# Hybrid conv and RWKV layer, gated FFN, sliding-window attention, gated FFN

A Trainium2 kernel in Tile, and a series of changes to it. Each change is traced through the code, then its result is given.

The kernel keeps activations feature-major and runs the large projections in `gemm`, which takes weights and activations split into F32R high and low parts and sums three products in an `acc_ps` bank. Weight blocks are streamed by `Weights` through the `raw`, `hi` and `lo` pools, while much of the rest of the work (RWKV chunks, convolutions, evictions, attention) is written as Python generators in `bg`. `step_bg` interleaves these generators between matmuls according to `may_step`, an estimate of engine times, and `drain` forces them to their end. Names in `held`, the `ev` and `toks` dictionaries and the `evicts` list limit how many generators use a shared tag or bank at once. Each engine takes its instructions in the order in which they are issued, and data dependencies and slot reuse become waits between engines.

## The inputs

The reference program's inputs, by name, type and shape:

~~~text
x: float32 [1, 256, 2048]
meta_tokens: float32 [16, 2048]
g_pre_mix: float32 [2048]
w_in: float32 [2048, 6592]
conv_w: float32 [3, 1024]
mu_rwkv: float32 [3520]
w_decay_up: float32 [96, 1024]
w0: float32 [1024]
a_up: float32 [96, 1024]
a0: float32 [1024]
g_up: float32 [256, 1024]
k_k: float32 [1024]
k_a: float32 [1024]
r_k: float32 [16, 64]
ln_x_w: float32 [1024]
ln_x_b: float32 [1024]
w_out: float32 [2048, 2048]
g_post_mix: float32 [2048]
g_pre_ffn: float32 [2048]
w_gate_up: float32 [2048, 11264]
conv_ffn: float32 [3, 5632]
w_down: float32 [5632, 2048]
g_post_ffn: float32 [2048]
rel_bias_table_2: float32 [32, 32]
hgrn_lb_logits_2: float32 [1, 2048]
norm_g_2: float32 [1, 4, 2048]
ffn_w_up_2: float32 [1, 2048, 11264]
ffn_conv_2: float32 [1, 3, 11264]
ffn_w_down_2: float32 [1, 5632, 2048]
swa_w_in_2: float32 [1, 2048, 3072]
swa_w_out_2: float32 [1, 2048, 2048]
swa_sinks_2: float32 [1, 32]
diff_w_in_2: float32 [0, 2048, 6144]
diff_w_out_2: float32 [0, 2048, 2048]
diff_lambda_2: float32 [0, 4, 64]
diff_subln_g_2: float32 [0, 128]
hgrn_w_in_2: float32 [0, 2048, 8192]
hgrn_w_out_2: float32 [0, 2048, 2048]
hgrn_norm_g_2: float32 [0, 128]
dsa_w_in_2: float32 [0, 2048, 4176]
dsa_w_out_2: float32 [0, 2048, 2048]
~~~

## The kernel

This version passes the check below. Parts that the changes do not touch are left out, as marked.

~~~python
import math
from contextlib import ExitStack
import numpy as np
import concourse.bass as bass
import concourse.tile as tile
from concourse import mybir
from concourse._compat import with_exitstack
F32 = mybir.dt.float32
F32R = mybir.dt.float32r
AF = mybir.ActivationFunctionType
ALU = mybir.AluOpType
AX = mybir.AxisListType
PSUM = bass.MemoryType.PSUM
DRAM = bass.MemoryType.DRAM
P = 128
D = 2048
KB = D // P
SEQ = 256
META = 16
T = SEQ + META
T0 = 14
NT = T - T0
TC = T - 12
DFF = 5632
FB = DFF // P
CW = 1024
RW = 1024
RMS_EPS = 1e-6
GN_EPS = 64e-5
DECAY = math.exp(-0.5)
CH = 64
NCK = 5
NH = 32
LN_SHIFT = 16
PARTS = [(0, 12), (12, 12), (24, 12), (36, 8)]
UK = 2
LOOK = 2.5
STEPS = ("v", "a", "g", "pe", "pe2")
TABLE_TANH = "exp_and_others"
TABLE_LN = "natural_log_exp_and_others"
TABLE_SILU = "silu_and_others"
class Plan:
    def __init__(self):
        self.pe = 0.0
        self.ready = None
class Meter:
    def __init__(self, eng, fixed, per, plan):
        self._eng, self._fixed, self._per, self._plan = eng, fixed, per, plan
        self.t = 0.0
    def __getattr__(self, name):
        f = getattr(self._eng, name)
        plan = self._plan
        def call(o, *args, **kw):
            n = 1
            for s in o.shape[1:]:
                n *= s
            cost = self._fixed + self._per * n * (6.0 if name == "reciprocal" else 1.0)
            pe = name in ("matmul", "transpose")
            t = max(plan.pe if pe else self.t, plan.pe if plan.ready is None else plan.ready) + cost
            if pe:
                plan.pe = t
            else:
                self.t = t
            if plan.ready is not None:
# ... lines 65 to 67 left out
class Weights:
# ... lines 69 to 85 left out
    def load_to(self, j):
        while self.n_load < min(len(self.loads), j):
            w, col, ncols, k0, nk = self.loads[self.n_load]
            t = self.raw_pool.tile([P, nk * ncols], F32, tag="raw", name="raw")
            v = t.rearrange("p (k c) -> p k c", c=ncols)
            self.nc.sync.dma_start(v, w[k0 * P:(k0 + nk) * P, col:col + ncols].rearrange("(k p) c -> p k c", p=P))
            self.raw[self.n_load] = t
            self.n_load += 1
    def ensure(self, u, ahead=0):
        n = len(self.units) - 1
        while self.n_split <= min(u + ahead, n):
# ... lines 97 to 100 left out
            hi = self.hi_pool.tile([P, nk * ncols], F32R, tag="hi", name="hi")
# ... lines 102 to 108 left out
    def finish(self, keep):
        while len(self.pending) > keep:
            s, raw, hi = self.pending.pop(0)
            lo = self.lo_pool.tile(list(hi.shape), F32R, tag="lo", name="lo")
            self.dve.tensor_tensor(lo, raw, hi.bitcast(F32), op=ALU.subtract)
            self.lo[s] = lo.rearrange("p (k c) -> p k c", c=self.units[s][4])
@with_exitstack
def kernel_body(ctx, tc, a, out):
    nc = tc.nc
    ctx.enter_context(tc.manual_schedule())
    ctx.enter_context(nc.allow_non_contiguous_dma(reason="weight blocks, small relayouts"))
    pln = Plan()
    V = Meter(nc.vector, 0.07, 1.04e-3, pln)
    A = Meter(nc.scalar, 0.14, 0.84e-3, pln)
    G = Meter(nc.gpsimd, 0.19, 2.0e-3, pln)
    PEM = Meter(nc.tensor, 0.01, 1.67e-3, pln)
    mm = PEM.matmul
    transpose = PEM.transpose
    w_in = a["w_in"]
    w_out = a["w_out"]
    w_gu = a["w_gate_up"]
    w_dn = a["w_down"]
    s_in = a["swa_w_in_2"][0]
    s_out = a["swa_w_out_2"][0]
    f_up = a["ffn_w_up_2"][0]
    f_dn = a["ffn_w_down_2"][0]
    RC = 3 * CW
    def plan_cols(w, cols, k0=0, nk=KB, ncols=256):
        return [(w, c, ncols, k0, nk) for c in cols]
    order = [("R", 0), ("R", 1), ("C", 0), ("C", 1), ("R", 2), ("R", 3), ("C", 2), ("C", 3)]
    plan1 = [(w_in, RC + 3072, 192, 0, KB), (w_in, RC + 3264, 256, 0, KB)]
    for kind, jj in order:
        if kind == "R":
            plan1 += plan_cols(w_in, [RC + s * RW + jj * 256 for s in (1, 0, 2)])
        else:
            plan1 += plan_cols(w_in, [s * CW + jj * 256 for s in (1, 2, 0)])
    plan1 += plan_cols(w_out, (0,), 0, 6) + plan_cols(w_out, (0,), 6, 2) + plan_cols(w_out, range(256, D, 256), 0, 8)
# ... lines 146 to 164 left out
    def pool(stack, name, bufs, side=None, **kw):
        return stack.enter_context(tc.tile_pool(name=name, bufs=bufs, side=side, reuse_waits="tile", **kw))
# ... lines 167 to 169 left out
    mixp = pool(mixs, "mixp", 1, side="right")
    cst = pool(ctx, "cst", 1)
    xs = pool(ctx, "xs", 1)
    hpool = pool(ctx, "hpool", 1)
    dram = ctx.enter_context(tc.tile_pool(name="dscr", bufs=1, space=DRAM))
    acc_ps = ctx.enter_context(tc.tile_pool(name="accps", bufs=4, space=PSUM))
    bg_ps = ctx.enter_context(tc.tile_pool(name="bgps", bufs=4, space=PSUM))
    cur = {"W": Weights(nc, A, V, w1p, plan1, 3, 6, 4), "e": 0, "table": None}
    bg = []
    ready = {}
    bank_free = [0.0] * 4
    bank_user = [None] * 4
    nbank = [0]
    running = [None]
    def step(g):
        saved, caller, n0 = pln.ready, running[0], nbank[0]
        pln.ready, running[0] = ready.get(g, pln.pe), g
        out = None
        try:
            out = next(g)
        except StopIteration:
            bg.remove(g)
        ready[g], wants[g] = pln.ready, out
        for i in range(4):
            if bank_user[i] is g:
                bank_free[i], bank_user[i] = pln.ready, None
        for i in range(n0, nbank[0]):
            bank_free[i % 4], bank_user[i % 4] = 1e9 if g in bg else pln.ready, g
        pln.ready, running[0] = saved, caller
        if saved is not None:
            pln.ready = max(saved, ready[g])
        return out
    wants = {}
    engines = {"v": V, "a": A, "g": G}
    def may_step(g):
        w = wants.get(g)
        r = ready.get(g, 0.0)
        if w in held:
            return False
        if w in ("pe", "pe2"):
            return max([r] + [bank_free[(nbank[0] + i) % 4] for i in range(1 + (w == "pe2"))]) <= pln.pe
        e = engines.get(w)
        if e is None:
            return r <= pln.pe
        return r <= max(e.t, pln.pe) and e.t <= pln.pe + LOOK
    def step_bg():
        again = True
        while again:
            again = False
            for g in list(bg):
                if g in bg and may_step(g):
                    step(g)
                    again = again or wants[g] in STEPS
    def par(*fs):
        r0 = r1 = pln.ready
        for f in fs:
            pln.ready = r0
            f()
            r1 = r1 if r1 is None else max(r1, pln.ready)
        pln.ready = r1
    held = {}
    def hold(name):
        while name in held:
            yield name
        held[name] = running[0]
    def step_through(g):
        out = step(g) if g in bg else "v"
        while out in held:
            out = step(held[out])
        if out is None and g in bg:
            for o in [o for o in bg if o is not g]:
                if o in bg and wants.get(o) not in held:
                    step(o)
    def drain(*gs):
        while any(g in bg for g in gs):
            for g in gs:
                step_through(g)
    def bps(name="bg"):
        nbank[0] += 1
        return bg_ps.tile([P, 512], F32, tag="bg", name=name)
    evicts = []
    def evict(g):
        bg.insert(sum(e in bg for e in evicts), g)
        ready[g] = pln.pe + 0.1
        evicts.append(g)
    def gemm(widths, rhs_h, rhs_l, N, ps=None, start=True, stop=True, stagger=None, force=None):
        W, e = cur["W"], cur["e"]
        cur["e"] += 1
        u0, u1 = W.starts[e], W.starts[e + 1]
        k0 = W.units[u0][2]
        kl = W.units[u1 - 1][2] + W.units[u1 - 1][3] - 1
        if ps is None:
            while len(evicts) > 1:
                drain(evicts.pop(0))
            ps = [acc_ps.tile([P, 512], F32, tag="acc", name="acc") for _ in widths]
        cbs = []
        c0 = 0
        for m, pt in zip(widths, ps):
            cbs.append((c0, m, pt))
            c0 += m
        def run(u, some, last=None):
            _, _, uk0, unk, _ = W.units[u]
            for k in range(unk):
                kb = uk0 + k
                st = start and kb == k0
                sp = stop and kb == kl
                for c0, m, pt in some:
                    nc.tensor.matmul(pt[:m, :N], W.hi[u][:, k, c0:c0 + m], rhs_h(kb), start=st, stop=False)
                    nc.tensor.matmul(pt[:m, :N], W.lo[u][:, k, c0:c0 + m], rhs_h(kb), start=False, stop=False)
                pln.pe += 2 * (N / 2400.0 + 0.0025) * len(some)
                step_bg()
                for c0, m, pt in some:
                    nc.tensor.matmul(pt[:m, :N], W.hi[u][:, k, c0:c0 + m], rhs_l(kb), start=False, stop=sp)
                pln.pe += (N / 2400.0 + 0.0025) * len(some)
                if k == unk - 1:
                    W.ensure(u, W.ahead + 1 if last is None else min(last - u, W.ahead + 1))
                step_bg()
        if stagger:
            W.ensure(u1 - 1)
            for u in range(u0, u1):
                run(u, cbs[:1], u0 + W.ahead + 1)
            stagger[0](ps[0])
            for u in range(u0, u1):
                if u == u1 - 1:
                    stagger[1]()
                run(u, cbs[1:])
        else:
            for u in range(u0, u1):
                W.ensure(u)
                run(u, cbs)
                if force in bg:
                    step(force)
        for u in range(u0, u1):
            del W.hi[u], W.lo[u]
        return ps
    def need(name):
        if cur["table"] != name:
            nc.scalar.preload_act_table_set(name)
            cur["table"] = name
    def tanh(o, i, **kw):
        need(TABLE_TANH)
        A.activation(o, i, AF.Tanh, **kw)
    def ln_exp(o, i, scale, bias=None):
        need(TABLE_LN)
        A.activation(o, i, AF.Ln, scale=scale)
        if bias is None:
            A.activation(o, o, AF.Exp, scale=-0.5)
        else:
            A.activation(o, o, AF.Exp, scale=-0.5, bias=bias)
    def newton(y, x, half, t):
        A.activation(t, y, AF.Square)
        newton_end(y, x, half, t)
    def newton_end(y, x, half, t):
        V.scalar_tensor_tensor(t, x, -half, t, op0=ALU.mult, op1=ALU.mult)
        V.scalar_tensor_tensor(y, t, 1.5, y, op0=ALU.add, op1=ALU.mult)
    def rsqrt_mean(r, ps, t):
        ln_exp(r, ps, 1.0 / D)
        newton(r, ps, 0.5 / D, t)
    def split_x(hi, lo, src):
        A.activation(hi, src, AF.Copy)
        V.tensor_tensor(lo, src, hi.bitcast(F32), op=ALU.subtract)
    ph0s = ExitStack()
    ph0 = pool(ph0s, "ph0", 1)
    cc = cst.tile([P, 384], F32, name="cc")
# ... lines 334 to 337 left out
    xt = [ph0.tile([P, D], F32, name=f"xt{g}") for g in range(2)]
    mt = ph0.tile([META, D], F32, name="mt")
    gr = ph0.tile([KB, P], F32, name="gr")
# ... lines 341 to 347 left out
    ones = cst.tile([P, P], F32, name="ones")
    V.memset(ones, 1.0)
    cvals = cst.tile([P, 4], F32, name="cvals")
# ... lines 351 to 353 left out
    pcol = cst.tile([P, 640], F32, name="pcol")
# ... lines 355 to 357 left out
    def param(name, src, nrows, width=P):
        pidx[name] = n_rows[0]
        off = 0
        while off < nrows:
            t, r = divmod(n_rows[0], P)
            n = min(P - r, nrows - off)
            row_loads.append((t, r, n, width, src, off))
            off += n
            n_rows[0] += n
# ... lines 367 to 381 left out
    def pc(name, i=0, rows=P):
        j = pidx[name] + i
        return pcol[:rows, j:j + 1]
    prow = [ph0.tile([P, P], F32, name=f"prow{t}") for t in range(ptiles)]
# ... lines 386 to 390 left out
    gcol = cst.tile([P, KB], F32, name="gcol")
# ... lines 392 to 394 left out
    xh = xs.tile([P, KB, T], F32R, tag="xh", name="xh")
    xl = xs.tile([P, KB, T], F32R, tag="xl", name="xl")
    h_dram = dram.tile([P, KB, T], F32, name="h_dram")
    hst = ph0.tile([P, KB, T], F32, name="hst")
# ... lines 399 to 410 left out
    tb = ph0.tile([33, NH], F32, name="tb")
    ohm = ph0.tile([33, 384], F32, name="ohm")
# ... lines 413 to 415 left out
    dB = dram.tile([NH, 384], F32, name="dB")
# ... lines 417 to 421 left out
    rsb = hpool.tile([P, T], F32, tag="rs", name="rs_in")
    mu1 = cst.tile([P, 28], F32, name="mu1")
    wa_h = cst.tile([P, 16], F32, name="wa_h")
    ka_h = cst.tile([P, 16], F32, name="ka_h")
    def first_gen():
# ... lines 427 to 431 left out
        sst = ph0.tile([P, 3], F32, name="sst")
        junk = ph0.tile([P, D], F32, name="junk")
# ... lines 434 to 437 left out
        for i, (n, off) in enumerate(((META, 0), (P, META), (P, META + P))):
            dg = ph0.tile([P, P], F32, name=f"dg{i}")
# ... lines 440 to 456 left out
        ext = ph0.tile([32, 384], F32, name="ext")
        V.tensor_copy(ext, pe[0:32, 0:384])
        nc.gpsimd.dma_start(dB, ext)
    def mul(name, i=0, rows=P):
        j = pidx[name] + i
        return pcol[:rows, j:j + 1], mu1[:rows, j - pidx["mu_wd"]:j - pidx["mu_wd"] + 1]
# ... lines 463 to 471 left out
    mixc = mixp.tile([P, 8, NT], F32, tag="m0", name="mixc")
    mixr = mixp.tile([P, 8, NT], F32, tag="m1", name="mixr")
# ... lines 474 to 477 left out
    zs = [rp1.tile([P, T + 1], F32, name=f"z{i}") for i in range(2)]
    for z in zs:
        V.memset(z[:, 0:1], 0.0)
    WL = 17 + 4 * 65
    escan = rp1.tile([P, WL], F32, name="escan")
# ... lines 483 to 485 left out
    ARs = [rp1.tile([P, 2, NCK, 2, CH], F32, name=f"AR{i}") for i in range(2)]
    BKs = [rp1.tile([P, 2, NCK, 2, CH], F32, name=f"BK{i}") for i in range(2)]
    Vs = [rp1.tile([P, 2, NCK * CH], F32, name=f"V{i}") for i in range(2)]
# ... lines 489 to 492 left out
    rs2 = rp1.tile([P, TC], F32, name="rs2c")
    V.tensor_tensor(rs2, rsb[:, 12:], rsb[:, 12:], op=ALU.mult)
    wdt = rp1.tile([96, T], F32, name="wdt")
    adt = rp1.tile([96, T], F32, name="adt")
    sgt = rp1.tile([P, 2, T], F32, name="sgt")
    def meta_main(t):
        d = "p a (c s) -> p a c s" if len(t.shape) == 3 else "p (c s) -> p c s"
        return t[..., 0:META], t[..., META:T].rearrange(d, s=CH)
    def slots(t, prev):
        o = 0 if prev else 1
        return t[:, :, o:o + META], t[:, :, 17:].rearrange("p a (c s) -> p a c s", s=65)[:, :, :, o:o + CH]
    def pieces(*ts):
        yield [t[0] for t in ts]
        for p in range(2):
            yield [t[1][:, p] for t in ts]
    def shifted(z, mu_args, dst, rows=P):
        m, m1 = mul(*mu_args, rows)
        t1 = tmp.tile([P, T], F32, tag="t1c", name="t1", bufs=2)
        yield "a"
        A.activation(t1[:rows], z[:rows, 1:T + 1], AF.Copy, scale=m1)
        yield "v"
        for d, c0, c1 in dst if isinstance(dst, list) else [(dst, 0, T)]:
            v = (lambda t: t.rearrange("p (c s) -> p c s", s=CH)) if len(d.shape) == 3 else (lambda t: t)
            V.scalar_tensor_tensor(d, v(z[:rows, c0:c1]), m, v(t1[:rows, c0:c1]), op0=ALU.mult, op1=ALU.add)
    def wa_gen(pz):
        yield from hold("zs")
        yield "v"
        for i in range(2):
            V.tensor_tensor(zs[i][:96, 1:], pz[i][:96, :T], rsb[:96], op=ALU.mult)
        yield from shifted(zs[0], ("mu_wd", 0), wdt, 96)
        yield from shifted(zs[1], ("mu_ad", 0), adt, 96)
        held.pop("zs")
        yield "a"
        tanh(wdt, wdt)
    def gd_gen(pz):
# ... lines 528 to 537 left out
        V.tensor_scalar(sgt, sgt, 0.5, 0.5, op0=ALU.mult, op1=ALU.add)
    def co(h):
        return (h % 2) * P + (h // 2) * 64
    def rwkv(jj, ev):
# ... lines 542 to 545 left out
        wdu = rp2.tile([96, 256], F32, name="wdu")
        aau = rp2.tile([96, 256], F32, name="aau")
# ... lines 548 to 550 left out
        PC = rp2.tile([P, 2, NCK], F32, name="PC")
        bv = rp2.tile([P, 2, NT], F32, name="bv")
        yield from hold("tmp")
        def pair(tag):
            return tmp.tile([P, 2, WL if tag == "tw" else T], F32, tag=tag, name=tag)[:, :, :T]
# ... lines 556 to 580 left out
        Pm = tmp.tile([P, 2, WL], F32, tag="Pm", name="Pm")
        Pi = tmp.tile([P, 2, WL], F32, tag="Pi", name="Pi")
        wst = tmp.tile([P, 2, WL], F32, tag="tw", name="wst")
# ... lines 584 to 618 left out
        def k_norm():
            ln_exp(rn, ssk, float(2.0 ** LN_SHIFT), c_ln)
# ... lines 621 to 632 left out
        yield "v"
        for o, i, q in pieces((AR[:, :, 0, 0, 48:64], AR[:, :, 1:5, 0, :]), meta_main(kkn), slots(Pm, True)):
            V.scalar_tensor_tensor(o, i, -1.0, q, op0=ALU.mult, op1=ALU.mult)
        for s, src in ((1, k2), (0, b)):
            yield "v"
            for o, i, q in pieces((BK[:, :, 0, s, 48:64], BK[:, :, 1:5, s, :]), meta_main(src), slots(Pi, False)):
                V.tensor_tensor(o, i, q, op=ALU.mult)
        while "r" not in ev:
            yield
        rk = pair("sq")
        yield "v"
        for o, r_, kk in zip(meta_main(rk), (AR[:, :, 0, 1, 48:64], AR[:, :, 1:5, 1, :]), meta_main(k2)):
            for p in range(2):
                V.scalar_tensor_tensor(o[:, p], r_[:, p], pc("r_k", 2 * jj + p), kk[:, p], op0=ALU.mult, op1=ALU.mult)
        yield "pe2"
        pb = [bps(), bps()]
        for p in range(2):
            mm(pb[p][:, :T], bones, rk[:, p], start=True, stop=True)
        yield "a"
        for p in range(2):
            A.activation(bv[:, p, :], pb[p][:, T0:T], AF.Copy)
        yield "v"
        for r_, q in pieces((AR[:, :, 0, 1, 48:64], AR[:, :, 1:5, 1, :]), slots(Pm, False)):
            V.tensor_tensor(r_, r_, q, op=ALU.mult)
        held.pop("tmp")
        ev["r_done"] = True
        while "v" not in ev:
            yield
        yield "v"
        V.tensor_tensor(bv, bv, Vt[:, :, 48 + T0:], op=ALU.mult)
        AS = rp2.tile([P, NCK, 4, P], F32, name="AS")
        for cs in ((0, 1), (2, 3), (4,)):
            yield "pe2"
            pg = [bps(), bps()]
            for ci, c in enumerate(cs):
                for p in range(2):
                    for hh in range(2):
                        q = (2 * ci + p) * P
                        mm(pg[hh][:, q:q + P], BK[64 * hh:64 * hh + 64, p, c].rearrange("p s t -> p (s t)"),
                           AR[64 * hh:64 * hh + 64, p, c].rearrange("p s t -> p (s t)"), start=True, stop=True)
            nn = len(cs)
            yield "v"
            for hh in range(2):
                V.tensor_tensor(AS[:, cs[0]:cs[0] + nn, 2 * hh:2 * hh + 2, :],
                                pg[hh][:, :2 * nn * P].rearrange("p (c h s) -> p c h s", s=P, h=2),
                                gmask[:, None, None, :].to_broadcast([P, nn, 2, P]), op=ALU.mult)
        toks = {}
        tg = tok_gen(jj, BK, Vt, toks)
        bg.insert(bg.index(running[0]), tg)
        yield from hold("inv")
        dA = dram.tile([36, 32, 32], F32, tag="dA", name="dA", bufs=2)
        dX = dram.tile([36, 32, 32], F32, tag="dX", name="dX", bufs=2)
# ... lines 685 to 688 left out
        AU = rp1.tile([36, 32, 32], F32, tag="AU", name="AU")
        X = rp1.tile([36, 32, 32], F32, tag="X", name="X")
# ... lines 691 to 694 left out
        for i in range(31):
            n, m = i + 1, 31 - i
            px = rp1.tile([36, 256], F32, tag="px", name="px")
# ... lines 698 to 705 left out
        TG = rp1.tile([64, 512], F32, name="TG")
# ... lines 707 to 718 left out
        for i in range(16):
            c, h = 1 + i // 4, i % 4
            mm(p21[0:32, i * 32:(i + 1) * 32], TG[32:64, i * 32:(i + 1) * 32], AS[32:64, c, h, 32:64],
               start=True, stop=True)
        yield "a"
        A.activation(AS[0:32, 1:5, :, 32:64].rearrange("i c h t -> i (c h) t"),
                     p21[0:32].rearrange("i (u t) -> i u t", t=32), AF.Copy)
        held.pop("inv")
        gup = rp2.tile([P, 2, 256], F32, name="gup")
        nc.gpsimd.dma_start(gup, a["g_up"][:, c0:c0 + 256].rearrange("(b p) c -> p b c", p=P))
        S = None
        Yt = rp2.tile([P, 2, NT], F32, name="Yt")
        for c in range(NCK):
            while c not in toks:
                yield
            bt, uv = toks[c]
            yield "pe2"
            pW = [bps(), bps()]
            for h in range(4):
                p, hh = h % 2, h // 2
                mm(pW[hh][0:64, p * 64:(p + 1) * 64], AS[:, c, h, 0:64], uv[:, co(h):co(h) + 64],
                   start=p == 0, stop=S is None and p == 1)
            if S is not None:
                for p in range(2):
                    for hh in range(2):
                        mm(pW[hh][0:64, p * 64:(p + 1) * 64], AR[64 * hh:64 * hh + 64, p, c, 0, :],
                           S[64 * hh:64 * hh + 64, p, :], start=False, stop=p == 1)
            ws = rp2.tile([64, 2, 128], F32, name="ws")
            yield "v"
            par(lambda: V.tensor_copy(ws[:, 0], pW[0][0:64, 0:128]),
                lambda: A.activation(ws[:, 1], pW[1][0:64, 0:128], AF.Copy))
            yield "pe"
            pU = bps()
            for h in range(4):
                mm(pU[0:64, co(h):co(h) + 64], AS[0:64, c, h, 0:64],
                   ws[:, h // 2, (h % 2) * 64:(h % 2) * 64 + 64], start=True, stop=True)
            yield "v"
            V.tensor_copy(uv[0:64], pU[0:64, 0:256])
            yield "pe2"
            pS, pY = bps(), bps()
            if c + 1 < NCK:
                for h in range(4):
                    p, hh = h % 2, h // 2
                    mm(pS[64 * hh:64 * hh + 64, p * 64:(p + 1) * 64], bt[:, co(h):co(h) + 64],
                       uv[:, co(h):co(h) + 64], start=True, stop=True)
            r_s = pln.ready
            tt = 62 if c == 0 else 0
# ... lines 766 to 777 left out
            if c + 1 < NCK:
                Sn = rp2.tile([P, 2, 64], F32, name="S")
# ... lines 780 to 787 left out
                S = Sn
# ... lines 789 to 811 left out
        yield "a"
        ln_exp(rs, xe, 1.0)
        yield "a"
        A.activation(nt, rs, AF.Square)
        yield "v"
        newton_end(rs, xe, 0.5, nt)
        yield "v"
        V.tensor_tensor(yc, yc, rs, op=ALU.mult)
        for p in range(2):
            j = 2 * jj + p
# ... lines 822 to 824 left out
        for p in range(2):
            for kq in range(2):
                mm(pgt[p][:, :NT], gup[:, kq, p * P:(p + 1) * P], sgt[:, kq, T0:T], start=kq == 0, stop=kq == 1)
        yield "v"
        V.tensor_tensor(yc, yc, bv, op=ALU.add)
        for p in range(2):
            V.tensor_tensor(mixr[:, 2 * jj + p, :], yc[:, p], pgt[p][:, :NT], op=ALU.mult)
        held.pop("tmp")
        ev["g_done"] = True
    def tok_gen(jj, BK, Vt, toks):
        yield from hold("toks")
        for c in range(NCK):
            while c >= 2 and toks[c - 2] is not None:
                yield
            yield "pe"
            pt = bps()
            for p in range(2):
                transpose(pt[:, p * P:(p + 1) * P], BK[:, p, c].rearrange("p s t -> p (s t)"), ident)
                mm(pt[64:128, 256 + p * P:256 + (p + 1) * P], Vt[:, p, c * CH:(c + 1) * CH], ident,
                   start=True, stop=True)
            bt = rp2.tile([P, 256], F32, name="bt")
            uv = rp2.tile([P, 256], F32, name="uv")
            yield "a"
            A.activation(bt, pt[:, 0:256], AF.Copy)
            A.activation(uv[64:128], pt[64:128, 256:512], AF.Copy)
            yield "v"
            V.memset(uv[0:64], 0.0)
            toks[c] = (bt, uv)
        while toks[NCK - 1] is not None:
            yield
        held.pop("toks")
    done = set()
    def conv_c(zc, pcg, jj):
        yield "v"
        for i in range(2):
            V.tensor_tensor(zc[i], pcg[i][:, :TC], rs2, op=ALU.mult)
        done.add((jj, 0))
    def conv_h(zc, phx, jj):
        while (jj, 0) not in done:
            yield
        yield "v"
        for i in range(2):
            V.tensor_tensor(zc[i], phx[i][:, :TC], zc[i], op=ALU.mult)
        for i in range(2):
            j = 2 * jj + i
            t1 = tmp.tile([P, T], F32, tag="t1c", name="t1c", bufs=2)
# ... lines 871 to 879 left out
    def conv_b(zc, pgb, jj):
        while (jj, 1) not in done:
            yield
        yield "v"
        for i in range(2):
            V.tensor_tensor(mixc[:, 2 * jj + i, :], pgb[i][:, 2:TC], zc[i][:, :NT], op=ALU.mult)
# ... lines 886 to 889 left out
    def zev(pz, jj, nm):
# ... lines 891 to 894 left out
        if nm == "k":
            kt = tmp.tile([P, 2, T], F32, tag="kt", name="kt", bufs=2)
# ... lines 897 to 908 left out
    for kind, jj in order:
# ... lines 910 to 917 left out
        else:
            drain(*convs)
            zc = [tmp.tile([P, TC], F32, tag="zc", name="zc", bufs=2) for _ in range(2)]
# ... lines 921 to 924 left out
    cvs = xs.tile([P, 2, 8, NT], F32R, tag="xh", name="cvs")
    hpart = xs.tile([P, KB, NT], F32, tag="xl", name="hpart")
    for k in range(6):
        split_x(cvs[:, 0, k, :], cvs[:, 1, k, :], mixc[:, k, :])
    cva = lambda k: cvs[:, 0, k, :]
    cvb = lambda k: cvs[:, 1, k, :]
    def ev_part(c, pm):
        yield "v"
        par(lambda: V.tensor_copy(hpart[:, 2 * c, :], pm[0][:, :NT]),
            lambda: A.activation(hpart[:, 2 * c + 1, :], pm[1][:, :NT], AF.Copy))
    pm = gemm([P, P], cva, cvb, NT, stop=False)
    drain(*convs)
    for k in range(6, 8):
        split_x(cvs[:, 0, k, :], cvs[:, 1, k, :], mixc[:, k, :])
    gemm([P, P], cva, cvb, NT, ps=pm, start=False)
    evict(ev_part(0, pm))
    for c in range(1, 8):
        evict(ev_part(c, gemm([P, P], cva, cvb, NT)))
    drain(*evicts)
    drain(*[rw[jj] for jj in range(4)])
    rctx.close()
    hpool2 = pool(ctx, "hpool2", 1)
    w2s = ExitStack()
    w2p = [pool(ctx, n, b) for n, b in (("raw2", 3), ("hi2", 12), ("lo2", 12))]
    hacc = hpool2.tile([P, KB, NT], F32, tag="hacc", name="hacc")
    sst_ = {}
    def ss_tile(name, n, v=RMS_EPS * D / P):
        t = hpool2.tile([P, T], F32, tag=name, name=name)
        G.memset(t[:, :n], v)
        return t[:, :n]
    W2 = Weights(nc, A, V, w2p, plan2, 3, 12, 8)
    rwh = mixp.tile([P, 8, NT], F32R, tag="m0", name="rwh")
    rwl = xs.tile([P, 8, NT], F32R, tag="xh", name="rwl")
    for k in range(8):
        split_x(rwh[:, k, :], rwl[:, k, :], mixr[:, k, :])
    def inv_rms(pr, n, name):
        r = hpool2.tile([P, T], F32, tag=name, name=name)
        t = hpool2.tile([P, T], F32, tag="rtmp", name="rtmp")
        rsqrt_mean(r[:, :n], pr[:, :n], t[:, :n])
        return r[:, :n]
    def square(src, n):
        sq = hpool2.tile([P, n], F32, tag="sqn", name="sqn", bufs=4)
        A.activation(sq, src, AF.Square)
        return sq
    def ev_one(acc, k, pm, n, add):
        if add is None:
            V.tensor_copy(acc[:, k, :], pm[:, :n])
        else:
            V.tensor_tensor(acc[:, k, :], add[:, k, :], pm[:, :n], op=ALU.add)
    def ev_sum(acc, k0, pm, n, tp, add, ss):
        yield "v"
        for i in range(2):
            ev_one(acc, k0 + i, pm[i], n, add)
        for i in range(2 if ss is not None else 0):
            yield "a"
            sq = square(acc[:, k0 + i, :], n)
            yield "g"
            G.tensor_tensor(ss, ss, sq, op=ALU.add)
    def last_gemm(acc, rhs_h, rhs_l, n, tp, add, ss, between=None):
        st = {}
        def one(i, pm):
            ev_one(acc, KB - 2 + i, pm, n, add)
            st[i] = square(acc[:, KB - 2 + i, :], n)
        def before_last():
            drain(*evicts)
            evicts.clear()
            st["pr"] = bps()
            mm(st["pr"][:, :n], ones, ss, start=True, stop=False)
            mm(st["pr"][:, :n], ones, st[0], start=False, stop=False)
            if between is not None:
                between()
# ... lines 996 to 999 left out
    def resid(acc, pr, hsrc, n, gpost, gpre, tp):
        r = inv_rms(pr, n, "rpost")
        nh = xs.tile([P, KB, n], F32R, tag="xh", name="nh")
        nl = xs.tile([P, KB, n], F32R, tag="xl", name="nl")
        ssv, ssg = ss_tile("ss2", n), ss_tile("ss3", n, 0.0)
        def low(k):
            V.scalar_tensor_tensor(nl[:, k, :], acc[:, k, :], pc(*gpre(k)), nh[:, k, :].bitcast(F32),
                                   op0=ALU.mult, op1=ALU.subtract)
        pln.pe = max(pln.pe, V.t, A.t) + 4.0
        for k in range(KB):
            m1 = tp.tile([P, n], F32, tag="m1", name="m1", bufs=3)
            (V if k < 2 else G).tensor_tensor(m1, acc[:, k, :], r, op=ALU.mult)
            V.scalar_tensor_tensor(acc[:, k, :], m1, pc(*gpost(k)), hsrc(k), op0=ALU.mult, op1=ALU.add)
            A.activation(nh[:, k, :], acc[:, k, :], AF.Copy, scale=pc(*gpre(k)))
            if k:
                low(k - 1)
        low(KB - 1)
        def sums():
            for k in range(0, KB, 2):
                sq = []
                yield "a"
                for i in range(2):
                    sq.append(square(acc[:, k + i, :], n))
                yield "v"
                par(lambda: V.tensor_tensor(ssv, ssv, sq[0], op=ALU.add),
                    lambda: G.tensor_tensor(ssg, ssg, sq[1], op=ALU.add))
        g = sums()
        bg.append(g)
        def rs_of():
            while g in bg:
                yield
            pln.ready = max(pln.ready, ready[g])
            yield "pe"
            pr = bps()
            mm(pr[:, :n], ones, ssv, start=True, stop=False)
            mm(pr[:, :n], ones, ssg, start=False, stop=True)
            return inv_rms(pr, n, "rpre")
        return nh, nl, rs_of
    def ffn(fp, tp, nh, nl, rs_of, n, N, conv, both, accd):
# ... lines 1039 to 1042 left out
        fh, fl = {}, {}
        rs = []
        if both:
            zpad = [fp.tile([P, N + 2], F32, name=f"zpad{i}") for i in range(4)]
            for z in zpad:
                V.memset(z[:, 0:2], 0.0)
        def scaled(pz, slot):
            if both:
                V.tensor_tensor(zpad[slot][:, 2:], pz[:, :N], rs[0], op=ALU.mult)
                return zpad[slot]
            z = tp.tile([P, N + 2], F32, tag="zg", name="zg")
            V.tensor_tensor(z, pz[:, :N + 2], rs[0], op=ALU.mult)
            return z
        def conv3(z, cidx, tag, dst):
            t = tp.tile([P, N], F32, tag=tag, name="cv", bufs=3)
            yield "a"
            A.activation(t, z[:, 2:], AF.Copy, scale=pc(*cidx(2)))
            yield "v"
            V.scalar_tensor_tensor(t, z[:, 1:N + 1], pc(*cidx(1)), t, op0=ALU.mult, op1=ALU.add)
            V.scalar_tensor_tensor(t, z[:, 0:N], pc(*cidx(0)), t, op0=ALU.mult, op1=ALU.add)
            dst.append(t)
        def ev_gate(pg, b, gt):
            if b == 0:
                rs.append((yield from rs_of()))
            while not rs:
                yield
            yield "v"
            zz = [scaled(pg[i], i) for i in range(2)]
            for i in range(2):
                o = []
                yield from conv3(zz[i], (lambda tap, b=b + i: conv(0, tap, b)), "cv0", o)
                yield "a"
                need(TABLE_SILU)
                A.activation(o[0], o[0], AF.Silu)
                gt.append(o[0])
        def ev_up(pu, b, gt):
            us = []
            while not rs:
                yield
            yield "v"
            if both:
                zz = [scaled(pu[i], 2 + i) for i in range(2)]
            else:
                for i in range(2):
                    us.append(tp.tile([P, N], F32, tag="cv1", name="ut", bufs=3))
                    V.tensor_tensor(us[i], pu[i][:, :N], rs[0][:, n - N:], op=ALU.mult)
            for i in range(2):
                if both:
                    yield from conv3(zz[i], (lambda tap, b=b + i: conv(1, tap, b)), "cv1", us)
                while len(gt) <= i:
                    yield
                ut = us[i]
                yield "v"
                V.tensor_tensor(ut, ut, gt[i], op=ALU.mult)
                fh[b + i] = fp.tile([P, N], F32R, tag="fh", name="fh", bufs=14)
                fl[b + i] = fp.tile([P, N], F32R, tag="fl", name="fl", bufs=14)
# ... lines 1099 to 1128 left out
    with ExitStack() as st:
        tp = pool(st, "wo", 2)
        hin = [mixp.tile([P, 8, NT], F32, tag="m1", name="hin0"), tp.tile([P, 8, NT], F32, name="hin1", bufs=1)]
# ... lines 1132 to 1134 left out
        def pre():
            for u in range(12):
                W2.ensure(u)
                yield
# ... lines 1139 to 1154 left out
    with ExitStack() as st:
        fp = pool(st, "f1", 1)
        tp = pool(st, "f1t", 2)
        accd = hp3.tile([P, KB, N2], F32, tag="accd", name="accd")
        pr = ffn(fp, tp, nh, nl, rs_of, NT, N2, lambda w, tap, b: ("conv_ffn", tap * FB + b), False, accd)
        h1 = hacc[:, :, NT - N2:]
        nh, nl, rs_of = resid(accd, pr, lambda k: h1[:, k, :], N2, lambda k: ("g_post_ffn", k),
                              lambda k: ("norm_g", k), tp)
    with ExitStack() as st:
        ap = pool(st, "at", 1)
        tp = pool(st, "att", 2)
        nha = lambda k: nh[:, k, :]
        nla = lambda k: nl[:, k, :]
        sink = ap.tile([P, NH], F32, name="sink")
        sk = a["swa_sinks_2"]
        nc.gpsimd.dma_start(sink, bass.AP(tensor=sk.tensor, offset=sk.offset, ap=[[0, P], [1, NH]]))
        biases = {}
        def load_bias(i):
            t = tp.tile([P, 4, 256], F32, tag="bias", name="bias", bufs=2)
            nc.gpsimd.dma_start(t, bass.AP(tensor=dB.tensor, offset=dB.offset + 4 * i * 384,
                                           ap=[[1, P], [384, 4], [1, 256]]))
            biases[i] = t
        kT = ap.tile([P, 8, N2], F32, name="kT")
        vT = ap.tile([P, 4, N2], F32, name="vT")
        vt = ap.tile([P, 2, 512], F32, name="vt")
        of = hpool2.tile([P, KB, N2], F32, tag="hacc", name="of")
        rq = ap.tile([P, N2], F32, name="rq")
        rs, vt_done = [], []
        def ev_k(c, pk):
            if c == 0:
                rs.append((yield from rs_of()))
                yield "v"
                V.tensor_scalar(rq, rs[0], 0.125, None, op0=ALU.mult)
            while not rs:
                yield
            yield "v"
            for i in range(2):
                b = 2 * c + i
                for hh in range(2):
                    V.tensor_tensor(kT[64 * hh:64 * hh + 64, 2 * b + hh, :], pk[i][64 * hh:64 * hh + 64, :N2],
                                    rs[0][64 * hh:64 * hh + 64], op=ALU.mult)
            if c == 1:
                nc.gpsimd.dma_start(kT[64:128, 0:8:2, :], kT[0:64, 0:8:2, :])
                nc.gpsimd.dma_start(kT[0:64, 1:8:2, :], kT[64:128, 1:8:2, :])
                for i in range(2):
                    load_bias(i)
        def ev_v(c, pv):
            while not rs:
                yield
            yield "v"
            for i in range(2):
                V.tensor_tensor(vT[:, 2 * c + i, :], pv[i][:, :N2], rs[0], op=ALU.mult)
            if c == 1:
                for g in range(2):
# ... lines 1209 to 1220 left out
        def ev_q(i, pq):
            r2 = "p (b t) -> p b t"
            qT = tp.tile([P, 2, N2], F32, tag="qT", name="qT")
            yield "v"
            for p in range(2):
                V.tensor_tensor(qT[:, p, :].rearrange(r2, t=P)[:, :, ::-1], pq[p][:, :N2].rearrange(r2, t=P),
                                rq.rearrange(r2, t=P), op=ALU.mult)
            qTs[i] = qT
        def attn(i):
# ... lines 1230 to 1233 left out
            sb = tp.tile([P, 4, 384], F32, tag="sb", name="sb")
            mx = tp.tile([P, 2, 4], F32, tag="mx", name="mx")
# ... lines 1236 to 1252 left out
            nm = tp.tile([P, 2, 4], F32, tag="nm", name="nm")
            es = tp.tile([P, 2, 4], F32, tag="es", name="es")
            den = tp.tile([P, 2, 4], F32, tag="den", name="den")
# ... lines 1256 to 1276 left out
            PT = tp.tile([P, 4, 384], F32, tag="PT", name="PT", bufs=1)
# ... lines 1278 to 1293 left out
            for h in range(4):
                pr, hh = divmod(h, 2)
                o = pO[64 * hh:64 * hh + 64, pr * 256:(pr + 1) * 256]
                mm(o[:, 0:128], vt[:, 0, i * 64:(i + 1) * 64], PT[:, h, 128:256], start=True, stop=True)
                mm(o[:, 128:256], vt[:, 0, i * 64:(i + 1) * 64], PT[:, h, 256:384], start=True, stop=False)
                mm(o[:, 128:256], vt[:, 1, i * 64:(i + 1) * 64], PT[:, h, 0:128], start=False, stop=True)
            held.pop("PT")
            yield "v"
            V.tensor_copy(of[:, 2 * i:2 * i + 2, :].rearrange("p b (q t) -> p (b q) t", t=P)[:, :, ::-1],
                          pO.rearrange("p (b t) -> p b t", t=P))
        ags = []
        for i in range(8):
# ... lines 1306 to 1308 left out
            ags.append(attn(i))
            bg.append(ags[i])
        oh = xs.tile([P, KB, N2], F32R, tag="xh", name="oh")
        ol = xs.tile([P, KB, N2], F32R, tag="xl", name="ol")
        for k in range(12):
            split_x(oh[:, k, :], ol[:, k, :], of[:, k, :])
        oha = lambda k: oh[:, k, :]
        ola = lambda k: ol[:, k, :]
        pm0 = gemm([P, P], oha, ola, N2, stop=False)
        pm1 = gemm([P, P], oha, ola, N2, stop=False)
        drain(*ags)
        for k in range(12, 16):
            split_x(oh[:, k, :], ol[:, k, :], of[:, k, :])
            acc2 = hpool2.tile([P, KB, N2], F32, tag="hacc", name="acc2")
        ss = ss_tile("ssa", N2)
        gemm([P, P], oha, ola, N2, ps=pm0, start=False)
        evict(ev_sum(acc2, 0, pm0, N2, tp, None, ss))
        gemm([P, P], oha, ola, N2, ps=pm1, start=False)
        evict(ev_sum(acc2, 2, pm1, N2, tp, None, ss))
        for c in range(2, 7):
            evict(ev_sum(acc2, 2 * c, gemm([P, P], oha, ola, N2), N2, tp, None, ss))
        pr = last_gemm(acc2, oha, ola, N2, tp, None, ss)
        nh, nl, rs_of = resid(acc2, pr, lambda k: accd[:, k, :], N2, lambda k: ("norm_g", 16 + k),
                              lambda k: ("norm_g", 32 + k), tp)
    h2 = acc2
    accf = hp3.tile([P, KB, N2], F32, tag="accd", name="accf")
    with ExitStack() as st:
        fp = pool(st, "f2", 1)
        tp = pool(st, "f2t", 2)
        pr = ffn(fp, tp, nh, nl, rs_of, N2, N2,
                  lambda w, tap, b: ("ffn_conv", tap * 2 * FB + w * FB + b), True, accf)
        r = inv_rms(pr, N2, "rpost")
        for q in range(4):
            for k in range(4 * q, 4 * q + 4):
                m1 = tp.tile([P, N2], F32, tag="m1", name="m1", bufs=3)
                (G if k % 3 else V).tensor_tensor(m1, accf[:, k, :], r, op=ALU.mult)
                V.scalar_tensor_tensor(accf[:, k, :], m1, pc("norm_g", 48 + k), h2[:, k, :], op0=ALU.mult, op1=ALU.add)
            for g in range(2):
                pt = bps()
                for i in range(4):
                    transpose(pt[:, i * P:(i + 1) * P], accf[:, 4 * q + i, g * P:(g + 1) * P], ident)
                ot = tp.tile([P, 512], F32, tag="ot", name="oto", bufs=4)
                A.activation(ot, pt, AF.Copy)
                nc.sync.dma_start(out[0, g * P:(g + 1) * P, q * 512:(q + 1) * 512], ot)
def constants():
    i = np.arange(P)
# ... lines 1355 to 1371 left out
_INS = ["x", "meta_tokens", "g_pre_mix", "w_in", "conv_w", "mu_rwkv", "w_decay_up", "w0", "a_up", "a0", "g_up",
# ... lines 1373 to 1375 left out
def kernel(**inputs):
# ... lines 1377 to 1382 left out
    for name, arr in src.items():
        arrays[f"in_{name}_dram"] = arr
        aps[name] = nc.dram_tensor(f"in_{name}_dram", arr.shape, mybir.dt.from_np(arr.dtype),
                                   kind="ExternalInput").ap()
    out = nc.dram_tensor("out_0_dram", (1, SEQ, D), F32, kind="ExternalOutput").ap()
# ... lines 1388 to 1392 left out
~~~

## The check

Each version is built for the chip and then run in the instruction-level simulator with its race detector on. The run must end, and the outputs must be finite and agree with the reference within bounds. A version can fail by a data race (a PSUM bank conflict among them), a semaphore race, a deadlock, NaN or inf, wrong values, a read of memory that it has not written, or a refusal by the build. The simulator fills memory that was never written with NaN and refuses most reads of bytes that still belong to an earlier tile. Tile gives a tile its slot at its first write; tiles of one tag take their slots in the order in which the code first writes them, while other ready work may be reordered; a deadlock over slots is found when the kernel is built.

## Change 1, to the kernel above

~~~diff
--- before.py
+++ after.py
@@ -832,7 +832,6 @@
         held.pop("tmp")
         ev["g_done"] = True
     def tok_gen(jj, BK, Vt, toks):
-        yield from hold("toks")
         for c in range(NCK):
             while c >= 2 and toks[c - 2] is not None:
                 yield
@@ -847,12 +846,7 @@
             yield "a"
             A.activation(bt, pt[:, 0:256], AF.Copy)
             A.activation(uv[64:128], pt[64:128, 256:512], AF.Copy)
-            yield "v"
-            V.memset(uv[0:64], 0.0)
             toks[c] = (bt, uv)
-        while toks[NCK - 1] is not None:
-            yield
-        held.pop("toks")
     done = set()
     def conv_c(zc, pcg, jj):
         yield "v"
~~~

The edit removes the "toks" hold, the closing wait and the memset of `uv[0:64]` from `tok_gen`, so `toks[c]` is set right after the two activations. Two things are to be checked: whether every row of `uv` that the `pW` matmuls read has been written, and whether `bt` and `uv` slots shared by successive `tok_gen` generators are always released without a circular wait.

The `pW` matmuls take `uv[:, co(h):co(h) + 64]`, all 128 rows. `tok_gen` now writes only `uv[64:128]`, and rows 0:64 get their first write from `V.tensor_copy(uv[0:64], pU[0:64, 0:256])`, which follows `pW`. That is a read of unwritten rows, but only a run would meet it, and slots are settled at the build.

The throttle `while c >= 2 and toks[c - 2] is not None:` lets one generator own two unconsumed pairs and looks at its own `toks` alone. `rwkv(0)` pops "tmp" before its chunk loop, so `rwkv(1)` can insert its own `tg` while pairs of `rwkv(0)` are unconsumed. Two generators now claim up to four pairs.

The throttle's limit points to two slots for the tag. The third live `bt` is written by `A.activation(bt, pt[:, 0:256], AF.Copy)`, which waits for an older pair's slot. That pair's `bt` is released by its `pS` matmul, which needs `uv[0:64]`, hence `pU`, hence `A.activation(ws[:, 1], pW[1][0:64, 0:128], AF.Copy)`. This copy is issued later on ScalarE, a strict FIFO by the Trainium skill's "PSUM — Partial Sum Buffer". The circle closes.

Verdict: it deadlocks.

Result: the version deadlocked.

~~~text
DeadlockException: Deadlock detected!
Tile bt_2897 (needed by I-2906, InstActivation from kernel.py::66) is waiting for a slot of tag 'bt' (without tag= or offset=, a tile's tag is its name) of pool 'rp2' (bufs=2); all of that tag's slots are held by bt_2661, bt_2747.
Tile raw_2964 (needed by I-2965, InstDMACopy from kernel.py::91) is waiting for a slot of tag 'raw' (without tag= or offset=, a tile's tag is its name) of pool 'raw1' (bufs=3); all of that tag's slots are held by raw_2584, raw_2705, raw_2920.
If the tiles on a line above must be live at the same time, raise bufs= for their tag or give some of them another tag.
  line 1382, in kernel: with tile.TileContext(nc) as tc:
~~~

## Change 2, to the kernel above

This one passes the check and is taken as given; some later changes start from it.

~~~diff
--- before.py
+++ after.py
@@ -113,10 +113,14 @@
             self.dve.tensor_tensor(lo, raw, hi.bitcast(F32), op=ALU.subtract)
             self.lo[s] = lo.rearrange("p (k c) -> p k c", c=self.units[s][4])
 @with_exitstack
-def kernel_body(ctx, tc, a, out):
+def kernel_body(ctx, tc, a, out, dbg=None):
     nc = tc.nc
+    dbg = dbg or {}
     ctx.enter_context(tc.manual_schedule())
     ctx.enter_context(nc.allow_non_contiguous_dma(reason="weight blocks, small relayouts"))
+    def dump(name, ap):
+        if name in dbg:
+            nc.sync.dma_start(dbg[name], ap)
     pln = Plan()
     V = Meter(nc.vector, 0.07, 1.04e-3, pln)
     A = Meter(nc.scalar, 0.14, 0.84e-3, pln)
@@ -132,6 +136,7 @@
     s_out = a["swa_w_out_2"][0]
     f_up = a["ffn_w_up_2"][0]
     f_dn = a["ffn_w_down_2"][0]
+    stop = dbg.get("stop", 99)
     RC = 3 * CW
     def plan_cols(w, cols, k0=0, nk=KB, ncols=256):
         return [(w, c, ncols, k0, nk) for c in cols]
@@ -942,6 +947,8 @@
         evict(ev_part(c, gemm([P, P], cva, cvb, NT)))
     drain(*evicts)
     drain(*[rw[jj] for jj in range(4)])
+    dump("mixc", mixc)
+    dump("mixr", mixr)
     rctx.close()
     hpool2 = pool(ctx, "hpool2", 1)
     w2s = ExitStack()
@@ -1331,6 +1338,7 @@
         nh, nl, rs_of = resid(acc2, pr, lambda k: accd[:, k, :], N2, lambda k: ("norm_g", 16 + k),
                               lambda k: ("norm_g", 32 + k), tp)
     h2 = acc2
+    dump("h2", h2)
     accf = hp3.tile([P, KB, N2], F32, tag="accd", name="accf")
     with ExitStack() as st:
         fp = pool(st, "f2", 1)
~~~

## Change 3, to the kernel above

~~~diff
--- before.py
+++ after.py
@@ -736,7 +736,7 @@
             pW = [bps(), bps()]
             for h in range(4):
                 p, hh = h % 2, h // 2
-                mm(pW[hh][0:64, p * 64:(p + 1) * 64], AS[:, c, h, 0:64], uv[:, co(h):co(h) + 64],
+                mm(pW[hh][0:64, p * 64:(p + 1) * 64], AS[64:128, c, h, 0:64], uv[64:128, co(h):co(h) + 64],
                    start=p == 0, stop=S is None and p == 1)
             if S is not None:
                 for p in range(2):
@@ -847,8 +847,6 @@
             yield "a"
             A.activation(bt, pt[:, 0:256], AF.Copy)
             A.activation(uv[64:128], pt[64:128, 256:512], AF.Copy)
-            yield "v"
-            V.memset(uv[0:64], 0.0)
             toks[c] = (bt, uv)
         while toks[NCK - 1] is not None:
             yield
~~~

The edit limits the first `pW` matmuls to rows 64:128 of `AS` and `uv`, and removes the memset of `uv[0:64]` from `tok_gen`. Two things are to be checked: whether the sums in `pW` equal those taken over all 128 rows, and whether `uv[0:64]` is written from `pU` before the `pS` matmuls and later readers use it.

Before the edit, rows 0:64 of `uv` were zero when `pW` read them, because `V.memset(uv[0:64], 0.0)` came before `toks[c] = (bt, uv)`. Those rows added zero to each sum, so 64 rows give the same arithmetic. `V.tensor_copy(uv[0:64], pU[0:64, 0:256])` precedes the `pS` matmuls, so their 128-row reads find every row written.

The narrowing also changes which part of the array works. A 64-row operand starting at partition 64 runs in the lower row tile. In chunk 0 `S is None` and nothing follows into `pW`. In chunk 1 the h = 1 matmul writes `pW[0][0:64, 64:128]` from rows 64:128. After two more matmuls, p = 0 and hh = 0 writes `pW[0][0:64, 0:64]` from `AR[0:64, ...]` and `S[0:64, ...]`, the upper row tile.

Disjoint columns do not separate them, since bank and quadrants are the same. The Trainium skill's "TensorE: Matmul & The Clock Gate" shows matmuls in different row tiles running concurrently, and no wait on the h = 1 matmul stands between. Two unordered writes meet in one PSUM bank.

Verdict: it fails with a data race.

Result: the version failed with a data race.

~~~text
PsumBankConflict: PSUM bank conflict (core 0): PE WRITE(bg_2666) and the earlier PE WRITE(bg_2666) both use PSUM bank 4, partitions 0-31, and nothing orders them: the earlier instruction is PE instruction #1374 and engine PE is only synchronized with PE instructions through #1368. PSUM collision: two Tensor Engine matmuls from different row tiles (stationary operands at SBUF partitions 64 and 0, tiling mode 64x64) write the same PSUM bank quadrant (partitions 0-63 and 0-63) without ordering. The PE array runs different row tiles of one tiling mode concurrently; on trn2 this is NRT error 1004 (PSUM_COLLISION) at 4 or more fp32 columns per matmul and silently wrong sums at 1-2 columns. Order the two with a semaphore wait, or put them on different banks. (neuron-cc's scheduler fences such pairs, in a pass concourse does not run; Tile serializes the accesses to each PSUM bank.)
[cut]
~~~

## Change 4, on top of change 2

~~~diff
--- before.py
+++ after.py
@@ -947,8 +947,6 @@
         evict(ev_part(c, gemm([P, P], cva, cvb, NT)))
     drain(*evicts)
     drain(*[rw[jj] for jj in range(4)])
-    dump("mixc", mixc)
-    dump("mixr", mixr)
     rctx.close()
     hpool2 = pool(ctx, "hpool2", 1)
     w2s = ExitStack()
@@ -1069,10 +1067,8 @@
             V.scalar_tensor_tensor(t, z[:, 0:N], pc(*cidx(0)), t, op0=ALU.mult, op1=ALU.add)
             dst.append(t)
         def ev_gate(pg, b, gt):
-            if b == 0:
+            if not rs:
                 rs.append((yield from rs_of()))
-            while not rs:
-                yield
             yield "v"
             zz = [scaled(pg[i], i) for i in range(2)]
             for i in range(2):
@@ -1188,7 +1184,7 @@
         rq = ap.tile([P, N2], F32, name="rq")
         rs, vt_done = [], []
         def ev_k(c, pk):
-            if c == 0:
+            if not rs:
                 rs.append((yield from rs_of()))
                 yield "v"
                 V.tensor_scalar(rq, rs[0], 0.125, None, op0=ALU.mult)
@@ -1338,7 +1334,6 @@
         nh, nl, rs_of = resid(acc2, pr, lambda k: accd[:, k, :], N2, lambda k: ("norm_g", 16 + k),
                               lambda k: ("norm_g", 32 + k), tp)
     h2 = acc2
-    dump("h2", h2)
     accf = hp3.tile([P, KB, N2], F32, tag="accd", name="accf")
     with ExitStack() as st:
         fp = pool(st, "f2", 1)
~~~

The edit makes `ev_gate` and `ev_k` call `rs_of` whenever `rs` is empty instead of only for the first block, and drops three dumps. Two things are to be checked: whether no second `ev_gate` starts before the first has appended to `rs`, and whether no second `ev_k` starts while the first is suspended inside `rs_of`.

An `ev_up` waits at `while len(gt) <= i:` for its own block's gate, and `gemm` runs `drain(evicts.pop(0))` until one entry is left before it takes `acc` tiles. Once a gate and its `ev_up` are both queued, the next `gemm` completes the gate, `rs.append` included, so a gate queued later finds `rs` filled.

In the attention two `ev_k` are queued. The first sits in `rs_of` at `while g in bg:`, yielding None until `sums` ends. When it is drained, `step_through` answers each None by stepping the other generators, so the second `ev_k` takes its first step with `rs` empty and enters `rs_of` too.

`hpool2` has one buffer, so one "rpre" slot. The first result becomes `rs[0]` and holds it. The second result's first write, the `Ln` activation, needs that slot. Its release needs the last reads of `rs[0]`, among them the second `ev_k`'s own `V.tensor_scalar(rq, rs[0], 0.125, None, op0=ALU.mult)`. On VectorE that stands behind `newton_end` of the second result, which cannot start before the `Ln`. Nothing in the circle moves.

Verdict: it deadlocks.

Result: the version deadlocked.

~~~text
DeadlockException: Deadlock detected!
Tile raw_17875 (needed by I-17876, InstDMACopy from kernel.py::91) is waiting for a slot of tag 'raw' (without tag= or offset=, a tile's tag is its name) of pool 'raw2' (bufs=3); all of that tag's slots are held by raw_17604, raw_17672, raw_17740.
Tile rpre_17844 (needed by I-17846, InstActivation from kernel.py::66) is waiting for a slot of tag 'rpre' (without tag= or offset=, a tile's tag is its name) of pool 'hpool2' (bufs=1); all of that tag's slots are held by rpre_17823.
Tile acc_17990 (needed by I-17992, InstMatmult from kernel.py::282) is waiting for a slot of tag 'acc' (without tag= or offset=, a tile's tag is its name) of pool 'accps' (bufs=4); all of that tag's slots are held by acc_17642, acc_17643, acc_17835, acc_17836.
[cut]
~~~

## Change 5, on top of change 2

This one passes the check and is taken as given; later changes start from it.

~~~diff
--- before.py
+++ after.py
@@ -34,7 +34,7 @@
 LN_SHIFT = 16
 PARTS = [(0, 12), (12, 12), (24, 12), (36, 8)]
 UK = 2
-LOOK = 2.5
+LOOK = 1.0
 STEPS = ("v", "a", "g", "pe", "pe2")
 TABLE_TANH = "exp_and_others"
 TABLE_LN = "natural_log_exp_and_others"
@@ -183,7 +183,6 @@
     bg = []
     ready = {}
     bank_free = [0.0] * 4
-    bank_user = [None] * 4
     nbank = [0]
     running = [None]
     def step(g):
@@ -195,11 +194,8 @@
         except StopIteration:
             bg.remove(g)
         ready[g], wants[g] = pln.ready, out
-        for i in range(4):
-            if bank_user[i] is g:
-                bank_free[i], bank_user[i] = pln.ready, None
         for i in range(n0, nbank[0]):
-            bank_free[i % 4], bank_user[i % 4] = 1e9 if g in bg else pln.ready, g
+            bank_free[i % 4] = pln.ready
         pln.ready, running[0] = saved, caller
         if saved is not None:
             pln.ready = max(saved, ready[g])
@@ -653,12 +649,12 @@
         pb = [bps(), bps()]
         for p in range(2):
             mm(pb[p][:, :T], bones, rk[:, p], start=True, stop=True)
-        yield "a"
-        for p in range(2):
-            A.activation(bv[:, p, :], pb[p][:, T0:T], AF.Copy)
         yield "v"
         for r_, q in pieces((AR[:, :, 0, 1, 48:64], AR[:, :, 1:5, 1, :]), slots(Pm, False)):
             V.tensor_tensor(r_, r_, q, op=ALU.mult)
+        yield "a"
+        for p in range(2):
+            A.activation(bv[:, p, :], pb[p][:, T0:T], AF.Copy)
         held.pop("tmp")
         ev["r_done"] = True
         while "v" not in ev:
@@ -1326,7 +1322,8 @@
         drain(*ags)
         for k in range(12, 16):
             split_x(oh[:, k, :], ol[:, k, :], of[:, k, :])
-            acc2 = hpool2.tile([P, KB, N2], F32, tag="hacc", name="acc2")
+        dump("of", of)
+        acc2 = hpool2.tile([P, KB, N2], F32, tag="hacc", name="acc2")
         ss = ss_tile("ssa", N2)
         gemm([P, P], oha, ola, N2, ps=pm0, start=False)
         evict(ev_sum(acc2, 0, pm0, N2, tp, None, ss))
~~~

## Change 6, on top of change 5

~~~diff
--- before.py
+++ after.py
@@ -1184,7 +1184,7 @@
         rq = ap.tile([P, N2], F32, name="rq")
         rs, vt_done = [], []
         def ev_k(c, pk):
-            if c == 0:
+            if not rs:
                 rs.append((yield from rs_of()))
                 yield "v"
                 V.tensor_scalar(rq, rs[0], 0.125, None, op0=ALU.mult)
~~~

The edit makes `ev_k` call `rs_of` and compute `rq` whenever `rs` is empty, instead of only when `c == 0`. Two things are to be checked: whether the second `ev_k` cannot start while the first is suspended inside `rs_of`, and whether the "rpre" tile held in `rs[0]` keeps its slot until its last reader.

The first `ev_k` stays in `rs_of` at `while g in bg:` until `sums` has made its eight passes. `gemm` drains only `while len(evicts) > 1:`, so one pending eviction is allowed and the second `ev_k` is queued behind it. The next `gemm` drains the first; each None that it yields makes `step_through` step every other generator that does not wait on a held name. The second `ev_k` therefore evaluates `if not rs:` on an empty list and starts its own `rs_of`, which `c == 0` had kept it from.

Both calls end in `inv_rms(pr, n, "rpre")`, and `hpool2` is opened with one buffer. The first tile is `rs[0]`. The second tile's first write is `A.activation(o, i, AF.Ln, scale=scale)`, which waits for the slot of `rs[0]`.

The second `ev_k` goes on to read `rs[0]` itself, for `rq` and for the `kT` products. Those reads are issued on VectorE after the `newton_end` of the second tile. `newton_end` needs the second tile written, the write needs the slot, the slot needs those reads, and VectorE's in-order queue keeps the reads behind `newton_end`. The `acc` banks of the second `pk` stay held as well.

Verdict: it deadlocks.

Result: the version deadlocked.

~~~text
DeadlockException: Deadlock detected!
Tile raw_17875 (needed by I-17876, InstDMACopy from kernel.py::91) is waiting for a slot of tag 'raw' (without tag= or offset=, a tile's tag is its name) of pool 'raw2' (bufs=3); all of that tag's slots are held by raw_17604, raw_17672, raw_17738.
Tile rpre_17844 (needed by I-17846, InstActivation from kernel.py::66) is waiting for a slot of tag 'rpre' (without tag= or offset=, a tile's tag is its name) of pool 'hpool2' (bufs=1); all of that tag's slots are held by rpre_17823.
Tile acc_17990 (needed by I-17992, InstMatmult from kernel.py::278) is waiting for a slot of tag 'acc' (without tag= or offset=, a tile's tag is its name) of pool 'accps' (bufs=4); all of that tag's slots are held by acc_17642, acc_17643, acc_17835, acc_17836.
[cut]
~~~

## Change 7, on top of change 5

~~~diff
--- before.py
+++ after.py
@@ -1065,10 +1065,8 @@
             V.scalar_tensor_tensor(t, z[:, 0:N], pc(*cidx(0)), t, op0=ALU.mult, op1=ALU.add)
             dst.append(t)
         def ev_gate(pg, b, gt):
-            if b == 0:
+            if not rs:
                 rs.append((yield from rs_of()))
-            while not rs:
-                yield
             yield "v"
             zz = [scaled(pg[i], i) for i in range(2)]
             for i in range(2):
~~~

The edit makes `ev_gate` call `rs_of` whenever `rs` is empty, instead of only when `b == 0`, and removes its wait for `rs`. Two things are to be checked: whether a later `ev_gate` can start only after the first has appended to `rs`, and whether the "rpre" tile that `scaled` and `ev_up` read through `rs[0]` keeps its slot until its last reader.

The edit matters only if a gate with b > 0 takes its first step while `rs` is empty; otherwise the same instructions are issued. Each gate leaves two "cv0" tiles in `gt`, held until its block's `ev_up` multiplies by them, and the tag has `bufs=3`. The lines that queue them are left out, but two gates in a row would need four, so a block's `ev_up` must be queued before the next block's gate. That makes two entries in `evicts`, and the next `gemm` with fresh banks runs `drain(evicts.pop(0))` while more than one is left. The drained gate has run `rs.append` by its end, before the next gate exists. `b == 0` and `not rs` therefore select the same generator.

`rs_of` is called once per `ffn`, so one "rpre" tile is taken from the single-slot `hpool2`. `scaled` and `ev_up` read `rs[0]` before `fh[b + i]` is assigned, and the down products need every `fh`. The next "rpre" belongs to the `resid` called after `ffn` has returned. For its slot that tile's first write waits only for VectorE reads issued ahead of it, so no circle forms.

Verdict: it passes the check.

Result: the version passed the check.
